# Reworked start-up: smaller and merged input pieces, relative-bias expansion as one stacked matmul, moved constant loads, gate work and first matmuls

A Trainium2 kernel in Tile, reviewed for correctness before it was run.

## The reference

~~~python
import math
import jax, jax.numpy as jnp
from jax import lax
import numpy as np
D_MODEL = 1024
BATCH = 1
SEQ = 256
DEPTH = 1
MLSTM_HEADS = 4
MLSTM_HEAD_DIM = 256
MLSTM_WIDTH = MLSTM_HEADS * MLSTM_HEAD_DIM
MLSTM_CONV = 4
MLSTM_CHUNK = 64
MOBA_HEADS = 8
MOBA_HEAD_DIM = 128
MOBA_WIDTH = MOBA_HEADS * MOBA_HEAD_DIM
MOBA_BLOCK = 256
MOBA_TOPK = 3
MOBA_Q_CHUNK = 32
NUM_BUCKETS = 32
REL_MAX_DISTANCE = 128
D_FF = 2816
FFN_CONV = 3
ALPHA = (2 * DEPTH) ** 0.25
BETA = (8 * DEPTH) ** -0.25
LN_EPS = 1e-5
SPLIT_SIZES = (MLSTM_WIDTH, MLSTM_WIDTH, MLSTM_WIDTH, MLSTM_WIDTH,
               MLSTM_HEADS, MLSTM_HEADS,
               MOBA_WIDTH, MOBA_WIDTH, MOBA_WIDTH,
               D_MODEL, D_MODEL)
N_IN = 4 * MLSTM_WIDTH + 2 * MLSTM_HEADS + 3 * MOBA_WIDTH + 2 * D_MODEL
MLSTM_V_START = 2 * MLSTM_WIDTH
MLSTM_F_START = 4 * MLSTM_WIDTH + MLSTM_HEADS
MOBA_V_START = 4 * MLSTM_WIDTH + 2 * MLSTM_HEADS + 2 * MOBA_WIDTH
kernel_name = "hybrid_mlstm_moba_convffn_deepnorm"
def _split_cols(t, sizes):
    idx, acc = [], 0
    for s in sizes[:-1]:
        acc += s
        idx.append(acc)
    return jnp.split(t, idx, axis=-1)
def layer_norm(x, g, b):
    xf = x.astype(jnp.float32)
    mu = xf.mean(-1, keepdims=True)
    var = jnp.square(xf - mu).mean(-1, keepdims=True)
    return ((xf - mu) * lax.rsqrt(var + LN_EPS) * g + b).astype(x.dtype)
def causal_dwconv(x, w):
    k, c = w.shape
    return lax.conv_general_dilated(
        x, w[:, None, :], window_strides=(1,), padding=((k - 1, 0),),
        dimension_numbers=("NWC", "WIO", "NWC"), feature_group_count=c)
def to_heads(t, h, d):
    b, s, _ = t.shape
    return t.reshape(b, s, h, d).transpose(0, 2, 1, 3)
def mlstm_chunkwise(q, k, v, i_pre, f_pre):
    B, H, S, Dh = q.shape
    L = MLSTM_CHUNK
    nc = S // L
    def chunks(t):
        return jnp.moveaxis(t.reshape(B, H, nc, L, *t.shape[3:]), 2, 0)
    qf = q.astype(jnp.float32)
    kf = k.astype(jnp.float32) * (Dh ** -0.5)
    vf = v.astype(jnp.float32)
    log_f = jax.nn.log_sigmoid(f_pre.astype(jnp.float32))
    log_i = i_pre.astype(jnp.float32)
    b_cum = jnp.cumsum(chunks(log_f), axis=-1)
    causal = jnp.tril(jnp.ones((L, L), dtype=bool))
    def step(carry, xs):
        C, n, m = carry
        q_c, k_c, v_c, b_c, li_c = xs
        d_intra = jnp.where(causal, b_c[..., :, None] - b_c[..., None, :] + li_c[..., None, :], -jnp.inf)
        inter = b_c + m[..., None]
        m_q = jnp.maximum(inter, d_intra.max(-1))
        w_inter = jnp.exp(inter - m_q)
        s = jnp.einsum("bhld,bhsd->bhls", q_c, k_c) * jnp.exp(d_intra - m_q[..., None])
        num = w_inter[..., None] * jnp.einsum("bhld,bhde->bhle", q_c, C) + jnp.einsum("bhls,bhse->bhle", s, v_c)
        den = w_inter * jnp.einsum("bhld,bhd->bhl", q_c, n) + s.sum(-1)
        h = num / jnp.maximum(jnp.abs(den), jnp.exp(-m_q))[..., None]
        b_last = b_c[..., -1]
        d_state = b_last[..., None] - b_c + li_c
        m_new = jnp.maximum(b_last + m, d_state.max(-1))
        w_prev = jnp.exp(b_last + m - m_new)
        w_k = jnp.exp(d_state - m_new[..., None])
        C = w_prev[..., None, None] * C + jnp.einsum("bhl,bhld,bhle->bhde", w_k, k_c, v_c)
        n = w_prev[..., None] * n + jnp.einsum("bhl,bhld->bhd", w_k, k_c)
        return (C, n, m_new), h
    init = (jnp.zeros((B, H, Dh, Dh), jnp.float32), jnp.zeros((B, H, Dh), jnp.float32),
            jnp.zeros((B, H), jnp.float32))
    _, h = lax.scan(step, init, (chunks(qf), chunks(kf), chunks(vf), b_cum, chunks(log_i)))
    return jnp.moveaxis(h, 0, 2).reshape(B, H, S, Dh)
def head_norm(h, gain):
    mu = h.mean(-1, keepdims=True)
    var = jnp.square(h - mu).mean(-1, keepdims=True)
    hn = (h - mu) * lax.rsqrt(var + LN_EPS)
    B, H, S, Dh = h.shape
    return hn.transpose(0, 2, 1, 3).reshape(B, S, H * Dh) * gain.astype(jnp.float32)
def t5_bucket(rel):
    n = jnp.maximum(rel, 0)
    max_exact = NUM_BUCKETS // 2
    nf = jnp.maximum(n, max_exact).astype(jnp.float32)
    large = max_exact + (jnp.log(nf / max_exact) / math.log(REL_MAX_DISTANCE / max_exact)
                         * (NUM_BUCKETS - max_exact)).astype(jnp.int32)
    large = jnp.minimum(large, NUM_BUCKETS - 1)
    return jnp.where(n < max_exact, n, large)
def moba_attention(q, k, v, rel_bias):
    B, H, S, Dh = q.shape
    nb = -(-S // MOBA_BLOCK)
    s_pad = nb * MOBA_BLOCK
    pad = ((0, 0), (0, 0), (0, s_pad - S), (0, 0))
    k_blocks = jnp.pad(k, pad).reshape(B, H, nb, MOBA_BLOCK, Dh)
    v_blocks = jnp.pad(v, pad).reshape(B, H, nb, MOBA_BLOCK, Dh)
    k_mean = k_blocks.astype(jnp.float32).mean(axis=3)
    topk = min(MOBA_TOPK, nb)
    scale = Dh ** -0.5
    qc = MOBA_Q_CHUNK
    blk_pos = jnp.arange(MOBA_BLOCK, dtype=jnp.int32)
    b_idx = jnp.arange(B)[:, None, None, None]
    h_idx = jnp.arange(H)[None, :, None, None]
    h_idx5 = jnp.arange(H)[None, :, None, None, None]
    def chunk(c):
        start = c * qc
        q_c = lax.dynamic_slice_in_dim(q, start, qc, axis=2)
        q_pos = start + jnp.arange(qc, dtype=jnp.int32)
        own = start // MOBA_BLOCK
        gate = jnp.einsum("bhqd,bhnd->bhqn", q_c.astype(jnp.float32), k_mean)
        gate = jnp.where(jnp.arange(nb) < own, gate, -jnp.inf)
        _, sel = lax.top_k(gate, topk)
        valid = jnp.arange(topk) < own
        k_sel = k_blocks[b_idx, h_idx, sel]
        v_sel = v_blocks[b_idx, h_idx, sel]
        k_pos = sel[..., None] * MOBA_BLOCK + blk_pos
        bias_sel = rel_bias[t5_bucket(q_pos[:, None, None] - k_pos), h_idx5].astype(jnp.float32)
        logit_sel = jnp.einsum("bhqd,bhqtkd->bhqtk", q_c, k_sel).astype(jnp.float32) * scale + bias_sel
        logit_sel = jnp.where(valid[:, None], logit_sel, -jnp.inf)
        k_own = lax.dynamic_index_in_dim(k_blocks, own, axis=2, keepdims=False)
        v_own = lax.dynamic_index_in_dim(v_blocks, own, axis=2, keepdims=False)
        rel_own = q_pos[:, None] - (own * MOBA_BLOCK + blk_pos)[None, :]
        bias_own = jnp.moveaxis(rel_bias[t5_bucket(rel_own)], -1, 0).astype(jnp.float32)
        logit_own = jnp.einsum("bhqd,bhkd->bhqk", q_c, k_own).astype(jnp.float32) * scale + bias_own
        logit_own = jnp.where(rel_own >= 0, logit_own, -jnp.inf)
        logits = jnp.concatenate([logit_sel.reshape(B, H, qc, topk * MOBA_BLOCK), logit_own], axis=-1)
        p = jax.nn.softmax(logits, axis=-1)
        p_sel = p[..., :topk * MOBA_BLOCK].reshape(B, H, qc, topk, MOBA_BLOCK).astype(v.dtype)
        p_own = p[..., topk * MOBA_BLOCK:].astype(v.dtype)
        return (jnp.einsum("bhqtk,bhqtkd->bhqd", p_sel, v_sel)
                + jnp.einsum("bhqk,bhkd->bhqd", p_own, v_own))
    outs = lax.map(chunk, jnp.arange(S // qc))
    return jnp.moveaxis(outs, 0, 2).reshape(B, H, S, Dh)
def hybrid_mixer(x, w_in, b_in, conv_qk, mlstm_norm, rel_bias, w_branch_a, w_branch_b, w_out):
    B, S, _ = x.shape
    proj = jnp.einsum("bsd,dn->bsn", x, w_in) + b_in
    q_m, k_m, v_m, o_m, i_m, f_m, q_b, k_b, v_b, g_a, g_b = _split_cols(proj, SPLIT_SIZES)
    qk = jax.nn.silu(causal_dwconv(jnp.concatenate([q_m, k_m], axis=-1), conv_qk))
    q_m, k_m = jnp.split(qk, 2, axis=-1)
    h_m = mlstm_chunkwise(to_heads(q_m, MLSTM_HEADS, MLSTM_HEAD_DIM),
                         to_heads(k_m, MLSTM_HEADS, MLSTM_HEAD_DIM),
                         to_heads(v_m, MLSTM_HEADS, MLSTM_HEAD_DIM),
                         i_m.transpose(0, 2, 1), f_m.transpose(0, 2, 1))
    y_a = (jax.nn.sigmoid(o_m.astype(jnp.float32)) * head_norm(h_m, mlstm_norm)).astype(x.dtype)
    h_b = moba_attention(to_heads(q_b, MOBA_HEADS, MOBA_HEAD_DIM),
                         to_heads(k_b, MOBA_HEADS, MOBA_HEAD_DIM),
                         to_heads(v_b, MOBA_HEADS, MOBA_HEAD_DIM), rel_bias)
    y_b = h_b.transpose(0, 2, 1, 3).reshape(B, S, MOBA_WIDTH)
    merged = (jax.nn.sigmoid(g_a) * jnp.einsum("bsw,wd->bsd", y_a, w_branch_a)
              + jax.nn.sigmoid(g_b) * jnp.einsum("bsw,wd->bsd", y_b, w_branch_b))
    return jnp.einsum("bsd,de->bse", merged, w_out)
def conv_gated_mlp(x, w_up, conv_ffn, w_down):
    u = causal_dwconv(jnp.einsum("bsd,df->bsf", x, w_up), conv_ffn)
    g, up = jnp.split(u, 2, axis=-1)
    return jnp.einsum("bsf,fd->bsd", jax.nn.silu(g) * up, w_down)
def setup_inputs(seed: int = 0) -> dict:
    key = jax.random.key(seed)
    ks = jax.random.split(key, 16)
    nrm = jax.random.normal
    x = nrm(ks[0], (BATCH, SEQ, D_MODEL), jnp.float32)
    col_scale = jnp.ones((N_IN,), jnp.float32)
    col_scale = col_scale.at[MLSTM_V_START:MLSTM_V_START + MLSTM_WIDTH].set(BETA)
    col_scale = col_scale.at[MOBA_V_START:MOBA_V_START + MOBA_WIDTH].set(BETA)
    w_in = nrm(ks[1], (DEPTH, D_MODEL, N_IN), jnp.float32) * (D_MODEL ** -0.5) * col_scale
    b_in = 0.02 * nrm(ks[2], (DEPTH, N_IN), jnp.float32)
    b_in = b_in.at[:, MLSTM_F_START:MLSTM_F_START + MLSTM_HEADS].add(
        jnp.linspace(3.0, 6.0, MLSTM_HEADS, dtype=jnp.float32))
    conv_qk = nrm(ks[3], (DEPTH, MLSTM_CONV, 2 * MLSTM_WIDTH), jnp.float32) * (MLSTM_CONV ** -0.5)
    mlstm_norm = 1.0 + 0.02 * nrm(ks[4], (DEPTH, MLSTM_WIDTH), jnp.float32)
    rel_bias = 0.1 * nrm(ks[5], (NUM_BUCKETS, MOBA_HEADS), jnp.float32)
    w_branch_a = nrm(ks[6], (DEPTH, MLSTM_WIDTH, D_MODEL), jnp.float32) * (MLSTM_WIDTH ** -0.5)
    w_branch_b = nrm(ks[7], (DEPTH, MOBA_WIDTH, D_MODEL), jnp.float32) * (MOBA_WIDTH ** -0.5)
    w_out = nrm(ks[8], (DEPTH, D_MODEL, D_MODEL), jnp.float32) * (D_MODEL ** -0.5) * BETA
    ln1_g = 1.0 + 0.02 * nrm(ks[9], (DEPTH, D_MODEL), jnp.float32)
    ln1_b = 0.02 * nrm(ks[10], (DEPTH, D_MODEL), jnp.float32)
    w_up = nrm(ks[11], (DEPTH, D_MODEL, 2 * D_FF), jnp.float32) * (D_MODEL ** -0.5)
    conv_ffn = nrm(ks[12], (DEPTH, FFN_CONV, 2 * D_FF), jnp.float32) * (FFN_CONV ** -0.5)
    w_down = nrm(ks[13], (DEPTH, D_FF, D_MODEL), jnp.float32) * (D_FF ** -0.5) * BETA
    ln2_g = 1.0 + 0.02 * nrm(ks[14], (DEPTH, D_MODEL), jnp.float32)
    ln2_b = 0.02 * nrm(ks[15], (DEPTH, D_MODEL), jnp.float32)
    return {"x": x, "w_in": w_in, "b_in": b_in, "conv_qk": conv_qk, "mlstm_norm": mlstm_norm,
            "rel_bias": rel_bias, "w_branch_a": w_branch_a, "w_branch_b": w_branch_b,
            "w_out": w_out, "ln1_g": ln1_g, "ln1_b": ln1_b, "w_up": w_up, "conv_ffn": conv_ffn,
            "w_down": w_down, "ln2_g": ln2_g, "ln2_b": ln2_b}
def reference(x, w_in, b_in, conv_qk, mlstm_norm, rel_bias, w_branch_a, w_branch_b, w_out,
              ln1_g, ln1_b, w_up, conv_ffn, w_down, ln2_g, ln2_b):
    for l in range(DEPTH):
        mix = hybrid_mixer(x, w_in[l], b_in[l], conv_qk[l], mlstm_norm[l], rel_bias,
                           w_branch_a[l], w_branch_b[l], w_out[l])
        x = layer_norm(ALPHA * x + mix, ln1_g[l], ln1_b[l])
        ffn = conv_gated_mlp(x, w_up[l], conv_ffn[l], w_down[l])
        x = layer_norm(ALPHA * x + ffn, ln2_g[l], ln2_b[l])
    return x
_drawn_inputs = setup_inputs
def setup_inputs(seed=0):
    import zlib
    import numpy as np
    out = dict(_drawn_inputs(seed))
    spreads = {}
    factors = {'mlstm_norm': 24.868,
     'rel_bias': 24.701,
     'ln1_g': 2.737,
     'ln1_b': 2.814,
     'ln2_g': 8.261,
     'ln2_b': 8.244}
    for name, (base, spread) in spreads.items():
        noise = np.random.default_rng([zlib.crc32(name.encode()), seed]).standard_normal(out[name].shape)
        drawn = base * np.exp(spread * noise) if base else spread * noise
        out[name] = __import__('jax').numpy.asarray(drawn.astype(out[name].dtype))
    for name, factor in factors.items():
        out[name] = (out[name] * factor).astype(out[name].dtype)
    return out
~~~

## The kernel before

This version passed the check below.

Parts that the change does not touch are left out, as marked.

~~~python
import math
from contextlib import ExitStack
import numpy as np
import concourse.bass as bass
import concourse.tile as tile
from concourse import mybir
from concourse._compat import with_exitstack
F32 = mybir.dt.float32
F32R = mybir.dt.float32r
BF16 = mybir.dt.bfloat16
AF = mybir.ActivationFunctionType
ALU = mybir.AluOpType
PSUM = bass.MemoryType.PSUM
DRAM = bass.MemoryType.DRAM
P = 128
S = 256
D = 1024
KT = D // P
NG = 4
D_FF = 2816
NF = D_FF // P
NB = 32
REL_MAX = 128
ALPHA = 2.0 ** 0.25
EPS = 1e-5
ATT_SCALE = 128.0 ** -0.5
NEG = -1.0e30
LTOE = 384
WCOLS = KT * 264 + 64
V_BQM, V_BKM, V_BQB, V_BKB, V_BVB, V_BGA, V_BGB = 0, 8, 16, 24, 32, 40, 48
V_CQK, V_NORM, V_LN1G, V_LN1B, V_CFF = 56, 120, 128, 136, 144
NV = V_CFF + 3 * 2 * NF
O_QM, O_KM, O_VM, O_O, O_I, O_F = 0, 1024, 2048, 3072, 4096, 4100
O_QB, O_KB, O_VB, O_GA, O_GB = 4104, 5128, 6152, 7176, 8200
# ... lines 35 to 47 left out
def shift(kind, i):
# ... lines 49 to 52 left out
    if kind == "dn":
        return 40
    return 0 if kind == "wo" else 16
class Kernel:
    def __init__(self, ctx, tc, wst, wif, xt, x, vec, rows, bif, rel, ident, onehot, out):
        self.ctx, self.tc, self.nc = ctx, tc, tc.nc
        self.wst, self.wif_d, self.xt_d, self.x_d, self.vec_d = wst, wif, xt, x, vec
        self.rows_d, self.bif_d, self.rel_d = rows, bif, rel
        self.ident_d, self.onehot_d, self.out = ident, onehot, out
        self.order = chunk_order()
        self.raw, self.w, self.extra, self.summed = {}, {}, {}, {}
        self.evac, self.side_pe, self.side_elem, self.mixed = {}, {}, {}, {}
    def load(self, s):
        if s >= len(self.order):
            return
        t = self.stream.tile([P, 2048], F32, tag="raw", name=f"raw{s}", bufs=3)
        self.nc.sync.dma_start(t, self.wst[s])
        self.raw[s] = t
    def split_into(self, wh, wl, raw):
        self.nc.scalar.copy(wh, raw)
        self.nc.vector.tensor_sub(wl, raw, wh.bitcast(F32))
    def split(self, s):
        for f in self.split_parts(s):
            f()
    def split_parts(self, s):
        if s >= len(self.order) or s in self.w:
            return []
        raw = self.raw.pop(s)
        if s in self.extra:
            wh, wl = self.extra.pop(s)
            a = 8
        else:
            wh = self.stream.tile([P, WCOLS], F32R, tag="wh", name=f"wh{s}", bufs=3)
            wl = self.stream.tile([P, WCOLS], F32R, tag="wl", name=f"wl{s}", bufs=3)
            a = shift(*self.order[s])
        e, z, n, _ = odd(*self.order[s])
        last = self.order[s][0] == "dn" and self.order[s][1] >= NF // 2 - 3
        wh, wl = (t[:, a - e:a + 2048 + z + 2 * last] for t in (wh, wl))
        edges = sorted({0, 256 if e else 0, 2048 if self.order[s][0] == "up" and self.order[s][1] >= 6 else 1024, 2048 - n, 2048})
        cuts = [(*(t[:, self.col(s, b):self.col(s, b) + d - b] for t in (wh, wl)), raw[:, b:d])
                for b, d in zip(edges, edges[1:])]
        self.w[s] = (wh, wl)
        if last:
            self.summed[self.order[s][1] - (NF // 2 - 3)] = s, raw
        return [lambda c=c: self.split_into(*c) for c in cuts]
    def row_sums(self, n):
        s, raw = self.summed[n]
        for k in range(2):
            self.nc.scalar.activation(self.st[0]["r"], raw[:, k * D:(k + 1) * D], AF.Copy,
                                      accum_out=self.sums[:, n, k, 0:1])
    def split_sums(self, n):
        s, _ = self.summed.pop(n)
        a = self.col(s, D)
        wh, wl = (bass.AP(t.tensor, t.offset + D, [list(t.ap[0]), [a, 2], [1, 2]]) for t in self.w[s])
        self.split_into(wh, wl, self.sums[:, n])
    def col(self, s, c):
        e, z, n, _ = odd(*self.order[s])
        return c + (e if c >= 256 else 0) + (z if c >= 2048 - n else 0)
    def mm3(self, ps, ah, al, bh, bl, start, stop, first=None, only=(0, 1, 2)):
        a = (ah if first is None else first, ah, al)
        b = (bh, bl, bh)
        for i in only:
            self.nc.tensor.matmul(ps, a[i], b[i], start=start and i == 0, stop=stop and i == 2)
    def mm_feat(self, s, ps, xh, xl, mid=None):
        wh, wl = self.w.pop(s)
        _, _, n, first = odd(*self.order[s])
        ks = list(range(KT))
        for i, j in enumerate((1, 0) if first and n == P else (0, 1)):
            if i and mid:
                mid()
            js = ks[-1:] + ks[:-1] if first and 256 - n <= j * P else ks
            for k in js:
                a = self.col(s, k * 256 + j * P)
                self.mm3(ps[:, j, :], wh[:, a:a + P], wl[:, a:a + P], xh[:, k, :], xl[:, k, :], k == js[0],
                         k == js[-1])
    def mm_tok(self, s, ps, xh, xl, toks=(0, 1), kouter=False, ks=range(KT), first=None, only=(0, 1, 2),
               ends=(0, KT - 1)):
        todo = [(k, t) for k in ks for t in toks] if kouter else [(k, t) for t in toks for k in ks]
        for k, t in todo:
            c = slice(t * P, (t + 1) * P)
            a = self.col(s, k * 256)
            wh, wl = (w[:, a:a + 256] for w in self.w[s])
            self.mm3(ps[t], xh[:, k, c], xl[:, k, c], wh, wl, k == ends[0], k == ends[1],
                     first if (k, t) == todo[0] else None, only)
    def ps_main(self, name):
        return self.psum.tile([P, 2, 256], F32, tag="mm", name=name, bufs=3)
    def ps_side(self, shape, name):
        return self.psum.tile(shape, F32, tag="sd", name=name, bufs=5)
    def run(self):
        tc, nc, ctx = self.tc, self.nc, self.ctx
        const = ctx.enter_context(tc.tile_pool(name="const", bufs=1))
        self.stream = ctx.enter_context(tc.tile_pool(name="stream", bufs=3))
        self.psum = ctx.enter_context(tc.tile_pool(name="psum", bufs=1, space=PSUM))
        dram = ctx.enter_context(tc.tile_pool(name="dram", bufs=1, space=DRAM))
        self.const = const
        ctx.enter_context(tc.manual_schedule())
        y_cm = tc.tile_pool(name="y", bufs=1, side="right")
        yp = y_cm.__enter__()
        mix_cm = tc.tile_pool(name="mix", bufs=1)
        mp = mix_cm.__enter__()
        self.yp, self.mp = yp, mp
        pre_cm = tc.tile_pool(name="pre", bufs=1)
        self.xp = xp = pre_cm.__enter__()
        warm = xp.tile([P, 512], BF16, name="warm")
        nc.vector.memset(warm, 0.0)
        wps = self.ps_side([P, 512], "warm_ps")
        for i in range(8):
            nc.tensor.matmul(wps, warm[:, :P], warm, start=True, stop=True)
        xraw = xp.tile([P, KT, S], F32, tag="xraw", name="xraw")
        xth = mp.tile([P, KT, S], F32R, name="xth")
        xtl = mp.tile([P, KT, S], F32R, name="xtl")
        self.xth, self.xtl = xth, xtl
        bo = xp.tile([P, D], F32, name="bo")
        self.bvm = mp.tile([P, D], F32, name="bvm")
        bif = xp.tile([P, 8], F32, name="bif")
        ident = const.tile([P, P], F32, name="ident")
        vec = const.tile([P, NV], F32, name="vec")
        rel = xp.tile([NB, 8], F32, name="rel")
        onehot = xp.tile([NB, LTOE], F32, name="onehot")
        self.wif = xp.tile([P, KT, 8], F32, name="wif")
        self.xfirst = mp.tile([P, P + 16], F32R, name="xfirst")[:, 16:]
        sga = yp.tile([P, KT, S], F32, name="sga")
        self.sg = {"ga": sga, "gb": yp.tile([P, KT, S], F32, name="sgb")}
        yah, yal = (yp.tile([P, KT * S + 64], F32R, name=n) for n in ("yah", "yal"))
        self.yah, self.yal = (t[:, 0:KT * S].rearrange("p (k s) -> p k s", k=KT) for t in (yah, yal))
        self.ybh = yp.tile([P, KT, S], F32R, name="ybh")
        self.ybl = yp.tile([P, KT, S], F32R, name="ybl")
        self.sigo = sigo = mp.tile([P, 2, D], F32, name="sigo")
        self.ident, self.vec = ident, vec
        raw = [self.stream.tile([P, 2048], F32, tag="raw", name=f"raw{s}", bufs=3) for s in range(2)]
        raw += [self.sg["gb"].rearrange("p k s -> p (k s)"), sigo.rearrange("p k s -> p (k s)")]
        whl = [tuple(self.stream.tile([P, WCOLS], F32R, tag=n, name=f"{n}{s}", bufs=3) for n in ("wh", "wl"))
               for s in (0, 2, 3)]
        whl.insert(1, tuple(t[:, 24:24 + KT * S] for t in (yah, yal)))
        whl[3] = tuple(t[:, 48:48 + KT * 264] for t in whl[3])
        brow = sga[0:1, :, :].rearrange("p k s -> p (k s)")
        dma = nc.sync.dma_start
        cut = [(k // 4, slice(k % 4 * 512, k % 4 * 512 + 512)) for k in range(KT)]
        pieces = {0: 1, 1: 1, 2: 1, 3: 1, 4: 2, 6: 2}
        for k, (s, c) in enumerate(cut):
            dma(xraw[:, k], self.xt_d[:, k])
            for t in (2, 3, s) if k < 2 else (2, s, 3):
                if t == s:
                    dma(raw[s][:, c], self.wst[s, :, c])
                elif k in pieces:
                    d = slice(k * 256, (k + pieces[k]) * 256)
                    dma(raw[t][:, d], self.wst[t, :, d])
                if t == 3 and k == 0:
                    dma(self.wif, self.wif_d)
            if k == 3:
                dma(brow.rearrange("p (a d) -> p a d", a=2), self.rows_d[0:2, :].unsqueeze(0))
                dma(bif, self.bif_d.to_broadcast([P, 8]))
        nc.gpsimd.partition_broadcast(bo, brow[:, 0:D])
        nc.gpsimd.partition_broadcast(self.bvm, brow[:, D:2 * D])
        for t, d in ((rel, self.rel_d), (onehot, self.onehot_d), (ident, self.ident_d), (vec, self.vec_d)):
            nc.gpsimd.dma_start(t, d)
        v3 = [t.rearrange("p (k f) -> p k f", k=KT) for t in whl[3]]
        for k, (s, c) in enumerate(cut):
            self.split_into(xth[:, k], xtl[:, k], xraw[:, k])
            if k == 0:
                nc.gpsimd.tensor_copy(self.xfirst, xth[:, 0, 0:P])
            n = pieces.get(k, 0)
            d = slice(k * 256, (k + n) * 256)
            if n:
                self.split_into(whl[2][0][:, d], whl[2][1][:, d], raw[2][:, d])
            if k >= 2:
                self.split_into(whl[s][0][:, c], whl[s][1][:, c], raw[s][:, c])
            if k == 0:
                self.split_into(v3[0][:, :, 256:264], v3[1][:, :, 256:264], self.wif)
            if n:
                self.split_into(*(t[:, k:k + n, 0:256] for t in v3),
                                raw[3][:, d].rearrange("p (k f) -> p k f", k=n))
            if k < 2:
                self.split_into(whl[s][0][:, c], whl[s][1][:, c], raw[s][:, c])
        rh, rl = (xp.tile([NB, 8], F32R, name=f"rel{n}") for n in "hl")
        oneh = self.ybl.rearrange("p k s -> p (k s)")[0:NB, 0:LTOE]
        self.split_into(rh, rl, rel)
        nc.scalar.copy(oneh, onehot)
        self.step_o(whl, bo)
        for s in range(4, 9):
            if s == 7:
                self.split(4)
            self.load(s)
        g = nc.gpsimd
        self.hl = {n: (mp.tile([P, 2, S], F32R, name=n + "h"), mp.tile([P, 2, S], F32R, name=n + "l"))
                   for n in ("qm", "km", "kb")}
        self.qb = [mp.tile([P, 2, P], d, name=f"qb{n}") for n, d in (("h", F32R), ("l", F32R), ("f", F32))]
        self.kbf = mp.tile([P, 2, P], F32, name="kbf")
        self.vb = [mp.tile([P, S], d, name=f"vb{n}") for n, d in (("h", F32R), ("l", F32R), ("f", F32))]
        self.vmh = mp.tile([P, 2, 258], F32R, name="vmh")
        self.vml = mp.tile([P, 2, 258], F32R, name="vml")
        g.memset(self.vmh[:, :, 256:258].bitcast(F32), 1.0)
        g.memset(self.vml[:, :, 256:258].bitcast(F32), 0.0)
        self.cbuf = mp.tile([P, 2, S + 3], F32, name="cbuf")
        g.memset(self.cbuf[:, :, 0:3], 0.0)
        self.nM = mp.tile([P, S], F32, name="nM")
        self.nMb = mp.tile([P, S], F32, name="nMb")
        self.toe = mp.tile([P, 2, S], F32, name="toe")
        self.cv = {n: mp.tile([P, 2, S], F32, name="cv" + n) for n in ("qm", "km")}
        self.ones4 = xp.tile([4, 2 * S], F32, name="ones4")
        g.memset(self.ones4[:, 0:S], 1.0)
        g.memset(self.ones4[:, S:2 * S], 0.0)
        self.mhalf = const.tile([P, 2], F32, name="mhalf")
        g.memset(self.mhalf, -0.5)
        N = len(self.order)
        self.start_g = {}
        for s, (kind, i) in enumerate(self.order):
            if kind == "qm":
                self.start_g[i] = s
        self.pst = {}
        self.rel_bias_expand((rh, rl), oneh)
        self.gates_schedule(bif)
        for gi in range(NG):
            self.group_schedule(gi)
        self.bands = [dram.tile([2, P * LTOE], F32, name=f"band{i}") for i in range(NG)]
        self.table = dram.tile([8, LTOE], F32, name="table")
        self.mrows = dram.tile([4, S], F32, name="mrows")
        att_cm = tc.tile_pool(name="att", bufs=1)
        post_cm = tc.tile_pool(name="post", bufs=1)
        mg_cm = tc.tile_pool(name="merged", bufs=1)
        ffn_cm = tc.tile_pool(name="ffn", bufs=1)
        ahead_cm = tc.tile_pool(name="ahead", bufs=1, side="right")
        first = {k: self.order.index((k, 0)) for k in ("wa", "wo", "up")}
        for f in self.side_pe.pop(3) + [self.gate_sums] + self.o_sums:
            f()
        self.split(5)
        for s, (kind, i) in list(enumerate(self.order))[4:]:
            if s == 10:
                pre_cm.__exit__(None, None, None)
                self.open_att(att_cm.__enter__())
            if s == first["wa"]:
# ... lines 284 to 288 left out
                self.mgh = mg.tile([P, KT, S], F32R, name="mgh")
                self.mgl = mg.tile([P, KT, S], F32R, name="mgl")
            if s == first["wo"]:
# ... lines 292 to 294 left out
                for j in range(2):
                    self.extra[first["up"] + j] = tuple(
                        zp.tile([P, 2112], F32R, name=f"ahead{n}{j}") for n in "hl")
            if s == first["up"]:
# ... lines 299 to 301 left out
                self.fp.tile([P, 24], F32, name="gap")
            late = s == first["up"]
            self.elem_work(s, [] if late else self.split_parts(s + 2))
            self.load(s + 5)
            if s in (first["wo"], first["wo"] + 1):
                self.split(s + 4)
            getattr(self, "step_" + kind)(s, i)
            for f in self.side_pe.pop(s, []):
                f()
            if late:
# ... lines 312 to 316 left out
    def elem_work(self, s, split=()):
        work = self.evac.pop(s - 1, [])
        work = (list(work) if isinstance(work, (list, tuple)) else [work]) + self.side_elem.pop(s, [])
        work = self.mixed.pop(s, lambda w: w)(work)
        split = list(split)
        for f in work:
            if f is not None:
                f()
            elif split:
                split.pop(0)()
        for f in split:
            f()
    def open_att(self, ap):
        self.ap = ap
        self.pt = [(ap.tile([P, 2, P], F32R, name=f"pth{i}"), ap.tile([P, 2, P], F32R, name=f"ptl{i}"),
                    ap.tile([P, P], F32, name=f"ptf{i}")) for i in range(2)]
    def copy_band(self, g):
        self.nc.gpsimd.dma_start(self.bands[g].rearrange("h (p c) -> h p c", p=P),
                                 self.table[2 * g:2 * g + 2, :].unsqueeze(1).to_broadcast([2, P, LTOE]))
    def load_band(self, g):
        src = self.bands[g][:, 127:127 + P * (LTOE - 1)].rearrange("h (p c) -> p h c", c=LTOE - 1)
        self.nc.gpsimd.dma_start(self.toe, src[:, :, 0:S])
    def step_o(self, whl, bo):
        nc = self.nc
        mm = nc.tensor.matmul
        banks = [[self.ps_side([P, 512], f"ps_o0{t}") for t in "ab"]]
        banks += [[t.rearrange("p a b -> p (a b)")[:, 0:n] for t in (self.ps_main(f"ps_o{c}a"),
                                                                   self.ps_side([P, 2, 256], f"ps_o{c}b"))]
                  for c, n in ((2, 256), (3, 264))]
        self.psg = banks[2]
        def rows(k):
            a, b = (t[:, k % 4 * 512:k % 4 * 512 + 512] for t in whl[k // 4])
            for i, n in ((1, 256), (2, 264), (0, 0)) if k < 2 else ((1, 256), (0, 0), (2, 264)):
                yield (banks[i], *((t[:, k * n:k * n + n] for t in whl[i + 1]) if i else (a, b)))
        for k in range(KT):
            def go(ps, x, w, start, stop):
                for t in range(2):
                    mm(ps[t], x[:, k, t * P:(t + 1) * P], w, start=start and k == 0, stop=stop and k == KT - 1)
            for ps, wh, wl in rows(k):
                go(ps, self.xth, wh, True, False)
                go(ps, self.xtl, wh, False, False)
                go(ps, self.xth, wl, False, True)
        cols = [slice(0, 512), slice(512, 768), slice(768, D)]
        def add(i, t):
            c = cols[i]
            nc.vector.tensor_add(self.sigo[:, t, c], banks[i][t][:, 0:c.stop - c.start], bo[:, c])
        def sig(i):
            so = self.sigo[:, :, cols[i]]
            nc.scalar.activation(so, so, AF.Sigmoid)
        self.o_sums = [lambda i=i, t=t: add(i, t) for i in (2, 1) for t in range(2)]
        self.evac[3] = [lambda t=t: add(0, t) for t in range(2)] + [None, None]
        self.side_elem.setdefault(5, []).extend([lambda i=i: sig(i) for i in range(3)])
    def step_conv(self, s, n, g):
        nc = self.nc
        ps = self.ps_main(f"ps_{n}{g}")
        self.mm_feat(s, ps, self.xth, self.xtl)
        vb = (V_BQM if n == "qm" else V_BKM) + 2 * g
        ct = (0 if n == "qm" else 8) + 2 * g
        buf, cv = self.cbuf, self.cv[n]
        vec = self.vec
        def tap(t, j):
            c = V_CQK + t * 16 + ct + j
            return vec[:, c:c + 1]
        def taps():
            for j in range(2):
                nc.scalar.activation(buf[:, j, 3:], ps[:, j, :], AF.Identity, bias=vec[:, vb + j:vb + j + 1])
            for j in range(2):
                nc.vector.tensor_scalar(cv[:, j, :], buf[:, j, 3:], tap(3, j), None, op0=ALU.mult)
            for t in (2, 1, 0):
                for j in range(2):
                    nc.vector.scalar_tensor_tensor(cv[:, j, :], buf[:, j, t:t + S], tap(t, j), cv[:, j, :],
                                                   op0=ALU.mult, op1=ALU.add)
        def act():
            for m in ("qm", "km"):
                nc.scalar.activation(self.cv[m], self.cv[m], AF.Silu)
            for m in ("qm", "km"):
                self.split_into(*self.hl[m], self.cv[m])
        self.evac[s] = [taps, None, None, act] if n == "km" else [taps]
    def step_qm(self, s, g, *a):
# ... lines 396 to 398 left out
    def step_qb(self, s, g, *a):
        ps = self.ps_main(f"ps_qb{g}")
        self.mm_feat(s, ps, self.xth, self.xtl)
        h, l, f = self.qb
        self.evac[s] = lambda: self.split_heads(ps, V_BQB + 2 * g, slice(P, S), h, l, f)
    def step_kb(self, s, g, *a):
        ps = self.ps_main(f"ps_kb{g}")
        self.mm_feat(s, ps, self.xth, self.xtl)
        h, l = self.hl["kb"]
        self.evac[s] = lambda: self.split_heads(ps, V_BKB + 2 * g, slice(0, S), h, l, self.kbf)
    def split_heads(self, ps, voff, part, h, l, f):
        nc = self.nc
        bias = [self.vec[:, voff + j:voff + j + 1] for j in range(2)]
        for j in range(2):
            nc.scalar.activation(h[:, j, :], ps[:, j, part], AF.Identity, bias=bias[j])
        for j in range(2):
            nc.scalar.activation(f[:, j, :], ps[:, j, 0:P], AF.Identity, bias=bias[j])
        for j in range(2):
            nc.vector.scalar_tensor_tensor(l[:, j, :], ps[:, j, part], bias[j], h[:, j, :].bitcast(F32),
                                           op0=ALU.add, op1=ALU.subtract)
    def step_vm(self, s, g, *a):
        nc = self.nc
        ps = self.ps_main(f"ps_vm{g}")
        self.mm_tok(s, [ps[:, 0, :], ps[:, 1, :]], self.xth, self.xtl, first=self.xfirst)
        tmp = self.mp.tile([P, 2, 256], F32, tag="vtmp", name=f"vtmp{g}")
        def add():
            row = self.bvm[:, g * 256:(g + 1) * 256].unsqueeze(1).to_broadcast([P, 2, 256])
            nc.vector.tensor_add(tmp, ps, row)
        def cut():
            self.split_into(self.vmh[:, :, 0:256], self.vml[:, :, 0:256], tmp)
        self.evac[s] = [add, cut]
    def step_vb(self, s, g, *a):
        nc = self.nc
        ps = self.ps_main(f"ps_vb{g}")
        self.mm_tok(s, [ps[:, 0, :], ps[:, 1, :]], self.xth, self.xtl)
        h, l, f = self.vb
        def evac():
            self.split_into(h, l, ps[:, 0, :])
            nc.scalar.copy(f, ps[:, 1, :])
        self.evac[s] = evac
    def step_gate(self, s, n, g, voff):
        nc = self.nc
        ps = self.ps_main(f"ps_{n}{g}")
        self.mm_feat(s, ps, self.xth, self.xtl)
        def evac():
            for j in range(2):
                b = self.vec[:, voff + 2 * g + j:voff + 2 * g + j + 1]
                nc.scalar.activation(self.sg[n][:, 2 * g + j, :], ps[:, j, :], AF.Identity, bias=b)
        self.evac[s] = evac
    def step_ga(self, s, g, *a):
        self.step_gate(s, "ga", g, V_BGA)
    def step_gb(self, s, g, *a):
        self.step_gate(s, "gb", g, V_BGB)
    def rel_bias_expand(self, rel, onehot):
        nc = self.nc
        st = {}
        def pe():
            ps = self.ps_side([8, LTOE], "ps_rel")
            for i, r in enumerate(rel):
                nc.tensor.matmul(ps, r, onehot, start=i == 0, stop=i == 1)
            st["ps"] = ps
        def elem():
            ev = self.xp.tile([8, LTOE], F32, name="ev")
            nc.vector.tensor_scalar(ev, st["ps"], 1.0 / ATT_SCALE, None, op0=ALU.mult)
            nc.vector.memset(ev[:, 256:LTOE], NEG)
            nc.gpsimd.dma_start(self.table, ev)
            self.copy_band(0)
            self.load_band(0)
        self.side_pe.setdefault(3, []).append(pe)
        self.side_elem.setdefault(4, []).append(elem)
    def gates_schedule(self, bif):
        nc, mp = self.nc, self.xp
        st = {}
        v = nc.vector
        def e0():
            gt = mp.tile([P, 2, 8], F32, name="gt")
# ... lines 475 to 477 left out
        def p0():
            ps = self.ps_side([4, 2, S], "ps_gt")
            for w in range(2):
                for t in range(2):
                    nc.tensor.transpose(ps[:, w, t * P:(t + 1) * P], st["gt"][:, t, 4 * w:4 * w + 4], self.ident)
            st["ps"] = ps
        def e1():
            ps = st["ps"]
            big = mp.tile([P, KT, S], F32, tag="xraw", name="gates")
            fs, t1, F, G, M, nFM, nM = (big[0:4, k, :] for k in range(7))
            v.tensor_copy(fs, ps[:, 1, :])
            v.scalar_tensor_tensor(t1, fs, -1.0, fs, op0=ALU.mult, op1=ALU.min)
            nc.scalar.activation(t1, t1, AF.Exp)
            nc.scalar.activation(t1, t1, AF.Ln, bias=1.0)
            st["g"] = fs, t1, F, G, M, nFM, nM
        def e1b():
            fs, t1, F, G, M, nFM, nM = st["g"]
            one = self.ones4[:, 0:S]
            v.scalar_tensor_tensor(fs, fs, 0.0, t1, op0=ALU.min, op1=ALU.subtract)
            v.tensor_tensor_scan(F, one, fs, 0.0, op0=ALU.mult, op1=ALU.add)
        def e1c():
            fs, t1, F, G, M, nFM, nM = st["g"]
            v.tensor_sub(G, st["ps"][:, 0, :], F)
            v.tensor_tensor_scan(M, self.ones4[:, S:2 * S], G, 0.0, op0=ALU.max, op1=ALU.max)
        def e1d():
            fs, t1, F, G, M, nFM, nM = st["g"]
            v.tensor_scalar(self.nM[0:4, :], M, -1.0, None, op0=ALU.mult)
            v.scalar_tensor_tensor(nFM, F, -1.0, M, op0=ALU.mult, op1=ALU.subtract)
            st.update(G=G, nFM=nFM)
            nc.sync.dma_start(self.mrows, self.nM[0:4, :])
        def p1():
            ps = self.ps_side([P, 2, 2, 4], "ps_gc")
            for w, n in enumerate(("G", "nFM")):
                for t in range(2):
                    nc.tensor.transpose(ps[:, w, t, :], st[n][:, t * P:(t + 1) * P], self.ident[0:4, 0:4])
            st["gc"] = ps
        def e2():
            self.gcol = self.const.tile([P, 2, 4], F32, name="gcol")
            self.floor = self.const.tile([P, 2, 4], F32, name="floor")
            nc.scalar.copy(self.gcol, st["gc"][:, 0])
            self.floor_exp = lambda: nc.scalar.activation(self.floor, st["gc"][:, 1], AF.Exp)
        b = self.start_g[0]
        self.gate_sums = e0
        self.side_pe.setdefault(b, []).append(p0)
        self.mixed[b + 1] = lambda w: w[0:1] + [None, None] + w[1:] + [e1]
        self.mixed[b + 2] = lambda w: w + [e1b, None, e1c, None, e1d]
        self.side_pe.setdefault(b + 5, []).append(p1)
        self.gate_cols = e2
    def group_schedule(self, g):
        nc = self.nc
        v, a = nc.vector, nc.scalar
        st = {}
        b = self.start_g[g]
        def row_m():
            nc.sync.dma_start(self.nMb, self.mrows[g:g + 1, :].to_broadcast([P, S]))
        def pe_s():
            qh, ql = self.hl["qm"]
            kh, kl = self.hl["km"]
            pss = self.ps_side([P, 2, S], f"pss{g}")
            for k in range(2):
                self.mm3(pss[:, 1, :], kh[:, k, 0:P], kl[:, k, 0:P], qh[:, k, :], ql[:, k, :], k == 0, k == 1)
            for k in range(2):
                nc.tensor.matmul(pss[:, 0, P:], self.cv["km"][:, k, P:], self.cv["qm"][:, k, P:],
                                 start=k == 0, stop=k == 1)
            st["pss"] = pss
        def el_w():
            if g == 0:
                self.gate_cols()
            wt = self.ap.tile([P, 3, P], F32, tag="wt", name=f"wt{g}")
# ... lines 547 to 552 left out
        def el_s():
            sp = st["wt"]
            src = st["pss"].rearrange("p t c -> p (t c)")[:, P:]
            v.scalar_tensor_tensor(sp.rearrange("p t c -> p (t c)"), src, 1.0 / 16.0,
                                   sp.rearrange("p t c -> p (t c)"), op0=ALU.mult, op1=ALU.mult)
            sph = self.ap.tile([P, 3, P], F32R, tag="sph", name=f"sph{g}")
            spl = self.ap.tile([P, 3, P], F32R, tag="spl", name=f"spl{g}")
# ... lines 560 to 574 left out
        def el_n1():
            mv = self.ap.tile([P, 2, 2], F32, tag="mv", name=f"mv{g}")
            den = self.ap.tile([P, 2], F32, tag="den", name=f"den{g}")
            scl = self.ap.tile([P, 2], F32, tag="scl", name=f"scl{g}")
            yt = self.ap.tile([P, 2, S], F32, tag="yt", name=f"yt{g}")
            bs = self.ap.tile([P, 2, 6], F32, tag="bs", name=f"bs{g}")
            n = st["n"]
            T = range(2)
# ... lines 583 to 593 left out
        def el_n1b():
            mv, den, scl, yt = st["nn"]
            n = st["n"]
            for t in range(2):
                v.scalar_tensor_tensor(yt[:, t, :], n[t][:, 0:S], mv[:, t, 0:1],
                                       self.sigo[:, t, g * S:(g + 1) * S], op0=ALU.subtract, op1=ALU.mult)
                if t == 0:
                    v.tensor_mul(scl, mv[:, :, 1], den)
# ... lines 602 to 610 left out
        def pe_y():
            psy = self.ps_side([P, 2, S], f"psy{g}")
            for j in range(2):
                for t in range(2):
                    nc.tensor.transpose(psy[:, j, t * P:(t + 1) * P], st["yt"][:, t, j * P:(j + 1) * P], self.ident)
            st["psy"] = psy
        def el_y():
            for j in range(2):
                c = 2 * g + j
                gain = self.vec[:, V_NORM + c:V_NORM + c + 1]
                a.activation(self.yah[:, c, :], st["psy"][:, j, :], AF.Copy, scale=gain)
                v.scalar_tensor_tensor(self.yal[:, c, :], st["psy"][:, j, :], gain, self.yah[:, c, :].bitcast(F32),
                                       op0=ALU.mult, op1=ALU.subtract)
        def pe_l(i):
            qh, ql, qf = self.qb
            kh, kl = self.hl["kb"]
            ps = self.ps_side([P, 2, S], f"psl{g}_{i}")
            self.mm3(ps[:, 1, :], qh[:, i, :], ql[:, i, :], kh[:, i, :], kl[:, i, :], True, True)
            nc.tensor.matmul(ps[:, 0, 0:P], qf[:, i, :], self.kbf[:, i, :], start=True, stop=True)
            st["l", i] = ps
        def el_l(i):
            h = 2 * g + i
            ps = st["l", i]
            lg = self.ap.tile([P, 3, P], F32, tag="lg", name=f"lg{h}", bufs=2)
            mx = self.ap.tile([P, 2], F32, tag="mx", name=f"mx{h}", bufs=2)
            sm = self.ap.tile([P, 2], F32, tag="sm", name=f"sm{h}", bufs=2)
            seg = ((lg[:, 0, :], ps[:, 0, 0:P], self.toe[:, i, P:2 * P]),
                   (lg[:, 1:3, :].rearrange("p t c -> p (t c)"), ps[:, 1, :], self.toe[:, i, :]))
            for t, (o, p, tb) in enumerate(seg):
                v.tensor_tensor_reduce(out=o, in0=p, in1=tb, scale=ATT_SCALE, scalar=-3.0e38, op0=ALU.add, op1=ALU.max,
                                       accum_out=mx[:, t:t + 1])
            v.tensor_scalar(mx, mx, -1.0, None, op0=ALU.mult)
            st["p", i] = lg
            st["m", i] = seg, mx, sm
        def el_e(i):
            seg, mx, sm = st["m", i]
            for t, (o, p, tb) in enumerate(seg):
                a.activation(o, o, AF.Exp, bias=mx[:, t:t + 1], accum_out=sm[:, t:t + 1])
        def el_l2(i):
            seg, mx, sm = st["m", i]
            v.reciprocal(sm, sm)
            for t, (o, p, tb) in enumerate(seg):
                v.tensor_scalar(o, o, sm[:, t:t + 1], None, op0=ALU.mult)
        def pe_t(i):
            ps = self.ps_side([P, 3, P], f"pst{g}_{i}")
            for k in range(3):
                nc.tensor.transpose(ps[:, k, :], st["p", i][:, k, :], self.ident)
            st["t", i] = ps
        def el_t(i):
            th, tl, tf = self.pt[i]
            ps = st["t", i]
            self.split_into(th, tl, ps[:, 0:2, :])
            a.copy(tf, ps[:, 2, :])
        def pe_o():
            ps = self.ps_side([P, 2, S], f"pso{g}")
            vh, vl, vf = self.vb
            for i in range(2):
# ... lines 668 to 711 left out
    def open_post(self, pp):
        nc = self.nc
        self.pp = pp
        self.xtok = pp.tile([P, 2, D], F32, name="xtok")
        nc.gpsimd.dma_start(self.xtok, self.x_d.rearrange("(t p) d -> p t d", p=P))
        self.load_ln_rows(0)
        self.x1 = pp.tile([P, 2, D], F32, name="x1")
        self.x1h = pp.tile([P, KT, S], F32R, name="x1h")
        self.x1l = pp.tile([P, KT, S], F32R, name="x1l")
    def load_ln_rows(self, i):
        self.lnrow = []
        for j in range(2):
            t = self.pp.tile([P, D], F32, tag=f"lnrow{j}", name=f"lnrow{i}{j}")
# ... lines 725 to 795 left out
    def ln_tiles(self, name):
        pp = self.pp
        return {"r": pp.tile([P, D], F32, tag="lnr", name="r" + name, bufs=2),
                "bs": pp.tile([P, 3, 6], F32, tag="lnbs", name="bs" + name, bufs=2),
                "mv": pp.tile([P, 2], F32, tag="lnmv", name="mv" + name, bufs=2),
                "rs": pp.tile([P, 1], F32, tag="lnrs", name="rs" + name, bufs=2), "n": 0}
# ... lines 802 to 840 left out
    def step_up(self, s, i, *a):
# ... lines 842 to 844 left out
        if i < 2:
# ... lines 846 to 861 left out
            tu = self.fp.tile([P, 2, 2, S], F32, name="tu")
            def copy():
                for j in range(2):
                    self.nc.scalar.copy(tu[:, j], self.pt_up[j])
# ... lines 866 to 885 left out
    def up_evac(self, i, get_ps):
# ... lines 887 to 891 left out
        def conv():
            ps = get_ps()
            cu = st["cu"] = pp.tile([P, 2, S], F32, tag="cu", name=f"cu{i}", bufs=3)
# ... lines 895 to 901 left out
        def gate():
            cu = st["cu"]
            hh = pp.tile([P, S], F32R, tag="hh", name=f"hh{i}", bufs=6)
            hl = pp.tile([P, S], F32R, tag="hlo", name=f"hl{i}", bufs=6)
# ... lines 906 to 917 left out
    def step_dn(self, s, d, *a):
        nc = self.nc
        if d == 0:
# ... lines 921 to 924 left out
            self.sums = self.fp.tile([P, 3, 2, 2], F32, name="sums")
            nc.gpsimd.memset(self.sums, 0.0)
            self.few = self.fp.tile([P, 8], F32, name="few")
# ... lines 928 to 983 left out
    def finish(self):
        nc, v, g, act = self.nc, self.nc.vector, self.nc.gpsimd, self.nc.scalar
        r, c = self.st[1]["r"], self.x1[:, 0, :]
        junk = self.fp.tile([P, 512], F32, name="junk")
# ... lines 988 to 1022 left out
_INS = ["wst", "wif", "xt", "x", "vec", "rows", "bif", "rel", "ident", "onehot"]
# ... lines 1024 to 1068 left out
def kernel(**inputs):
# ... lines 1070 to 1076 left out
    for name in _INS:
        a = np.ascontiguousarray(lay[name])
        arrays[f"in_{name}_dram"] = a
        args.append(nc.dram_tensor(f"in_{name}_dram", a.shape, mybir.dt.from_np(a.dtype), kind="ExternalInput").ap())
    args.append(nc.dram_tensor("out_0_dram", (1, S, D), F32, kind="ExternalOutput").ap())
# ... lines 1082 to 1086 left out
~~~

## The change

The change shortens the start of the kernel. It loads and splits the first 512-column piece of the first weight chunk in halves, merges later x pieces, and moves `vec` and `ident` onto the sync queue behind the first streamed chunk. The relative-bias table is expanded by one 64-row matmul: the rounded high part and the residual sit on two partition halves against a duplicated one-hot matrix. That work moves off the critical path by one step. The gate arithmetic is divided so that its vector part runs earlier, and a few first matmuls are given operands that are ready sooner.

~~~diff
--- before.py
+++ after.py
@@ -87,9 +87,9 @@
             a = shift(*self.order[s])
         e, z, n, _ = odd(*self.order[s])
         last = self.order[s][0] == "dn" and self.order[s][1] >= NF // 2 - 3
         wh, wl = (t[:, a - e:a + 2048 + z + 2 * last] for t in (wh, wl))
-        edges = sorted({0, 256 if e else 0, 2048 if self.order[s][0] == "up" and self.order[s][1] >= 6 else 1024, 2048 - n, 2048})
+        edges = sorted({0, 256 if e else 0, 512 if s == 4 else 0, 2048 if self.order[s][0] == "up" and self.order[s][1] >= 6 else 1024, 2048 - n, 2048})
         cuts = [(*(t[:, self.col(s, b):self.col(s, b) + d - b] for t in (wh, wl)), raw[:, b:d])
                 for b, d in zip(edges, edges[1:])]
         self.w[s] = (wh, wl)
         if last:
@@ -166,10 +166,10 @@
         self.bvm = mp.tile([P, D], F32, name="bvm")
         bif = xp.tile([P, 8], F32, name="bif")
         ident = const.tile([P, P], F32, name="ident")
         vec = const.tile([P, NV], F32, name="vec")
-        rel = xp.tile([NB, 8], F32, name="rel")
-        onehot = xp.tile([NB, LTOE], F32, name="onehot")
+        rel = xp.tile([2 * NB, 8], F32, name="rel")
+        onehot = xp.tile([2 * NB, S], F32, name="onehot")
         self.wif = xp.tile([P, KT, 8], F32, name="wif")
         self.xfirst = mp.tile([P, P + 16], F32R, name="xfirst")[:, 16:]
         sga = yp.tile([P, KT, S], F32, name="sga")
         self.sg = {"ga": sga, "gb": yp.tile([P, KT, S], F32, name="sgb")}
@@ -183,18 +183,22 @@
         raw += [self.sg["gb"].rearrange("p k s -> p (k s)"), sigo.rearrange("p k s -> p (k s)")]
         whl = [tuple(self.stream.tile([P, WCOLS], F32R, tag=n, name=f"{n}{s}", bufs=3) for n in ("wh", "wl"))
                for s in (0, 2, 3)]
         whl.insert(1, tuple(t[:, 24:24 + KT * S] for t in (yah, yal)))
-        whl[3] = tuple(t[:, 48:48 + KT * 264] for t in whl[3])
+        whl[2], whl[3] = (tuple(t[:, 48:48 + KT * 264] for t in whl[s]) for s in (2, 3))
         brow = sga[0:1, :, :].rearrange("p k s -> p (k s)")
         dma = nc.sync.dma_start
         cut = [(k // 4, slice(k % 4 * 512, k % 4 * 512 + 512)) for k in range(KT)]
         pieces = {0: 1, 1: 1, 2: 1, 3: 1, 4: 2, 6: 2}
+        def halves(k):
+            return [slice(0, 256), slice(256, 512)] if k == 0 else [slice(0, 512)]
         for k, (s, c) in enumerate(cut):
-            dma(xraw[:, k], self.xt_d[:, k])
+            if k in pieces:
+                dma(xraw[:, k:k + pieces[k]], self.xt_d[:, k:k + pieces[k]])
             for t in (2, 3, s) if k < 2 else (2, s, 3):
                 if t == s:
-                    dma(raw[s][:, c], self.wst[s, :, c])
+                    for h in halves(k):
+                        dma(raw[s][:, c][:, h], self.wst[s, :, c][:, h])
                 elif k in pieces:
                     d = slice(k * 256, (k + pieces[k]) * 256)
                     dma(raw[t][:, d], self.wst[t, :, d])
                 if t == 3 and k == 0:
@@ -203,17 +207,20 @@
                 dma(brow.rearrange("p (a d) -> p a d", a=2), self.rows_d[0:2, :].unsqueeze(0))
                 dma(bif, self.bif_d.to_broadcast([P, 8]))
         nc.gpsimd.partition_broadcast(bo, brow[:, 0:D])
         nc.gpsimd.partition_broadcast(self.bvm, brow[:, D:2 * D])
-        for t, d in ((rel, self.rel_d), (onehot, self.onehot_d), (ident, self.ident_d), (vec, self.vec_d)):
+        twice = (2, NB)
+        for t, d in ((rel, self.rel_d.unsqueeze(0).to_broadcast([*twice, 8])),
+                     (onehot, self.onehot_d[:, 0:S].unsqueeze(0).to_broadcast([*twice, S]))):
             nc.gpsimd.dma_start(t, d)
         v3 = [t.rearrange("p (k f) -> p k f", k=KT) for t in whl[3]]
         for k, (s, c) in enumerate(cut):
-            self.split_into(xth[:, k], xtl[:, k], xraw[:, k])
+            n = pieces.get(k, 0)
+            d = slice(k * 256, (k + n) * 256)
+            if n:
+                self.split_into(*(t[:, k:k + n] for t in (xth, xtl, xraw)))
             if k == 0:
                 nc.gpsimd.tensor_copy(self.xfirst, xth[:, 0, 0:P])
-            n = pieces.get(k, 0)
-            d = slice(k * 256, (k + n) * 256)
             if n:
                 self.split_into(whl[2][0][:, d], whl[2][1][:, d], raw[2][:, d])
             if k >= 2:
                 self.split_into(whl[s][0][:, c], whl[s][1][:, c], raw[s][:, c])
@@ -222,18 +229,24 @@
             if n:
                 self.split_into(*(t[:, k:k + n, 0:256] for t in v3),
                                 raw[3][:, d].rearrange("p (k f) -> p k f", k=n))
             if k < 2:
-                self.split_into(whl[s][0][:, c], whl[s][1][:, c], raw[s][:, c])
-        rh, rl = (xp.tile([NB, 8], F32R, name=f"rel{n}") for n in "hl")
-        oneh = self.ybl.rearrange("p k s -> p (k s)")[0:NB, 0:LTOE]
-        self.split_into(rh, rl, rel)
-        nc.scalar.copy(oneh, onehot)
+                for h in halves(k):
+                    self.split_into(whl[s][0][:, c][:, h], whl[s][1][:, c][:, h], raw[s][:, c][:, h])
+        both = xp.tile([2 * NB, 8], F32R, name="relhl")
+        oneh = self.ybl.rearrange("p k s -> p (k s)")[0:2 * NB, 0:S]
+        def rel_split():
+            nc.scalar.copy(both, rel)
+            nc.scalar.copy(oneh, onehot)
+            nc.vector.tensor_sub(both[NB:], rel[NB:], both[NB:].bitcast(F32))
         self.step_o(whl, bo)
         for s in range(4, 9):
             if s == 7:
                 self.split(4)
             self.load(s)
+            if s == 4:
+                dma(vec, self.vec_d)
+                dma(ident, self.ident_d)
         g = nc.gpsimd
         self.hl = {n: (mp.tile([P, 2, S], F32R, name=n + "h"), mp.tile([P, 2, S], F32R, name=n + "l"))
                    for n in ("qm", "km", "kb")}
         self.qb = [mp.tile([P, 2, P], d, name=f"qb{n}") for n, d in (("h", F32R), ("l", F32R), ("f", F32))]
@@ -259,9 +272,9 @@
         for s, (kind, i) in enumerate(self.order):
             if kind == "qm":
                 self.start_g[i] = s
         self.pst = {}
-        self.rel_bias_expand((rh, rl), oneh)
+        self.rel_bias_expand(both, oneh)
         self.gates_schedule(bif)
         for gi in range(NG):
             self.group_schedule(gi)
         self.bands = [dram.tile([2, P * LTOE], F32, name=f"band{i}") for i in range(NG)]
@@ -272,9 +285,9 @@
         mg_cm = tc.tile_pool(name="merged", bufs=1)
         ffn_cm = tc.tile_pool(name="ffn", bufs=1)
         ahead_cm = tc.tile_pool(name="ahead", bufs=1, side="right")
         first = {k: self.order.index((k, 0)) for k in ("wa", "wo", "up")}
-        for f in self.side_pe.pop(3) + [self.gate_sums] + self.o_sums:
+        for f in [self.gate_sums] + self.o_sums + [rel_split]:
             f()
         self.split(5)
         for s, (kind, i) in list(enumerate(self.order))[4:]:
             if s == 10:
@@ -346,15 +359,19 @@
         self.psg = banks[2]
         def rows(k):
             a, b = (t[:, k % 4 * 512:k % 4 * 512 + 512] for t in whl[k // 4])
             for i, n in ((1, 256), (2, 264), (0, 0)) if k < 2 else ((1, 256), (0, 0), (2, 264)):
-                yield (banks[i], *((t[:, k * n:k * n + n] for t in whl[i + 1]) if i else (a, b)))
+                if i or k:
+                    yield (banks[i], *((t[:, k * n:k * n + n] for t in whl[i + 1]) if i else (a, b)))
+                    continue
+                for h in (slice(0, 256), slice(256, 512)):
+                    yield [t[:, h] for t in banks[0]], a[:, h], b[:, h]
         for k in range(KT):
             def go(ps, x, w, start, stop):
                 for t in range(2):
                     mm(ps[t], x[:, k, t * P:(t + 1) * P], w, start=start and k == 0, stop=stop and k == KT - 1)
-            for ps, wh, wl in rows(k):
-                go(ps, self.xth, wh, True, False)
+            for i, (ps, wh, wl) in enumerate(rows(k)):
+                go(ps, self.xth, wh, i < 3, False)
                 go(ps, self.xtl, wh, False, False)
                 go(ps, self.xth, wl, False, True)
         cols = [slice(0, 512), slice(512, 768), slice(768, D)]
         def add(i, t):
@@ -429,9 +446,9 @@
         self.evac[s] = [add, cut]
     def step_vb(self, s, g, *a):
         nc = self.nc
         ps = self.ps_main(f"ps_vb{g}")
-        self.mm_tok(s, [ps[:, 0, :], ps[:, 1, :]], self.xth, self.xtl)
+        self.mm_tok(s, [ps[:, 0, :], ps[:, 1, :]], self.xth, self.xtl, first=self.xfirst if g == NG - 1 else None)
         h, l, f = self.vb
         def evac():
             self.split_into(h, l, ps[:, 0, :])
             nc.scalar.copy(f, ps[:, 1, :])
@@ -452,21 +469,19 @@
     def rel_bias_expand(self, rel, onehot):
         nc = self.nc
         st = {}
         def pe():
-            ps = self.ps_side([8, LTOE], "ps_rel")
-            for i, r in enumerate(rel):
-                nc.tensor.matmul(ps, r, onehot, start=i == 0, stop=i == 1)
-            st["ps"] = ps
+            st["ps"] = ps = self.ps_side([8, S], "ps_rel")
+            nc.tensor.matmul(ps, rel, onehot, start=True, stop=True)
         def elem():
             ev = self.xp.tile([8, LTOE], F32, name="ev")
-            nc.vector.tensor_scalar(ev, st["ps"], 1.0 / ATT_SCALE, None, op0=ALU.mult)
-            nc.vector.memset(ev[:, 256:LTOE], NEG)
+            nc.vector.tensor_scalar(ev[:, 0:S], st["ps"], 1.0 / ATT_SCALE, None, op0=ALU.mult)
+            nc.vector.memset(ev[:, S:LTOE], NEG)
             nc.gpsimd.dma_start(self.table, ev)
             self.copy_band(0)
             self.load_band(0)
-        self.side_pe.setdefault(3, []).append(pe)
-        self.side_elem.setdefault(4, []).append(elem)
+        self.side_pe.setdefault(4, []).append(pe)
+        self.side_elem.setdefault(5, []).append(elem)
     def gates_schedule(self, bif):
         nc, mp = self.nc, self.xp
         st = {}
         v = nc.vector
@@ -486,11 +501,13 @@
             big = mp.tile([P, KT, S], F32, tag="xraw", name="gates")
             fs, t1, F, G, M, nFM, nM = (big[0:4, k, :] for k in range(7))
             v.tensor_copy(fs, ps[:, 1, :])
             v.scalar_tensor_tensor(t1, fs, -1.0, fs, op0=ALU.mult, op1=ALU.min)
+            st["g"] = fs, t1, F, G, M, nFM, nM
+        def e1a():
+            t1 = st["g"][1]
             nc.scalar.activation(t1, t1, AF.Exp)
             nc.scalar.activation(t1, t1, AF.Ln, bias=1.0)
-            st["g"] = fs, t1, F, G, M, nFM, nM
         def e1b():
             fs, t1, F, G, M, nFM, nM = st["g"]
             one = self.ones4[:, 0:S]
             v.scalar_tensor_tensor(fs, fs, 0.0, t1, op0=ALU.min, op1=ALU.subtract)
@@ -518,9 +535,9 @@
             self.floor_exp = lambda: nc.scalar.activation(self.floor, st["gc"][:, 1], AF.Exp)
         b = self.start_g[0]
         self.gate_sums = e0
         self.side_pe.setdefault(b, []).append(p0)
-        self.mixed[b + 1] = lambda w: w[0:1] + [None, None] + w[1:] + [e1]
+        self.mixed[b + 1] = lambda w: w[0:1] + [e1, None, None] + w[1:] + [e1a]
         self.mixed[b + 2] = lambda w: w + [e1b, None, e1c, None, e1d]
         self.side_pe.setdefault(b + 5, []).append(p1)
         self.gate_cols = e2
     def group_schedule(self, g):
@@ -624,10 +641,16 @@
         def pe_l(i):
             qh, ql, qf = self.qb
             kh, kl = self.hl["kb"]
             ps = self.ps_side([P, 2, S], f"psl{g}_{i}")
+            def own():
+                nc.tensor.matmul(ps[:, 0, 0:P], qf[:, i, :], self.kbf[:, i, :], start=True, stop=True)
+            first = g == NG - 1 and i == 0
+            if first:
+                own()
             self.mm3(ps[:, 1, :], qh[:, i, :], ql[:, i, :], kh[:, i, :], kl[:, i, :], True, True)
-            nc.tensor.matmul(ps[:, 0, 0:P], qf[:, i, :], self.kbf[:, i, :], start=True, stop=True)
+            if not first:
+                own()
             st["l", i] = ps
         def el_l(i):
             h = 2 * g + i
             ps = st["l", i]
~~~

## The check

The check is the build for the chip, then a run in the instruction-level simulator with its race detector on. The run must end, and the outputs must be finite and agree with the reference within bounds. The ways it can end:

A. it passes
B. a data race: two accesses to the same memory (SBUF, PSUM or DRAM) that nothing orders, a PSUM bank conflict among them
C. a semaphore race: a wait that different increments can meet, or an increment or clear that is not ordered with a wait and can change what the wait sees
D. deadlock or hang: instructions wait on each other for ever, whether the build finds the cycle, the simulator stops, or the run times out
E. NaN or inf turns up in an output or on the way
F. wrong values: finite, but they differ from the reference by more than the check allows
G. a read of memory that was never written or still holds another tile's data, or an access out of bounds
H. the build refuses the kernel: no space, an operand or instruction that the hardware rules do not allow, or a check of the builder such as low-precision accumulation
I. the chip stops the program with an error

## The review, before the run

**PSUM accumulation in `step_o`.** This is the riskiest numeric change. At k=0 the rows are bank 1, bank 2, bank 0 columns 0:256, then bank 0 columns 256:512. `go(ps, self.xth, wh, i < 3, False)` sets start on the first three only.
- Each `ps_o0` tile is [P, 512] F32, which is 2 KiB and exactly one bank. The start on the left half clears the written-bits of the whole bank, as the Trainium skill's "PSUM — Partial Sum Buffer" describes.
- The right half's first matmul, without start, therefore overwrites. Its next two accumulate.
- From k=1 the 512-wide matmuls add to both halves.
- A start on the fourth row would have cleared the left half's bits and lost its k=0 sum. The condition avoids that.
- All 128 partitions are written, so no quadrant is left out.

**Stacked relative bias.** `rel` is [64, 8] and `onehot` is [64, 256], each holding its source twice.
- ACT rounds all 64 rows into `both`. DVE then replaces rows 32:64 with `rel - both`, in place, with both inputs starting in quadrant 1.
- The matmul with K=64 gives hi + lo, the same sum as the former two matmuls.
- Both operands are written as F32R, as before.
- Dropping columns 256:384 is safe. `ev[:, S:LTOE]` is set to NEG, and `ev[:, 0:S]` covers the rest.

**DMA shapes.** `rel` [64, 8] is filled from `rel_d.unsqueeze(0).to_broadcast([2, 32, 8])`, and `onehot` likewise. Element counts match, 512 and 16384, and flat order gives the right duplication. The SBUF side keeps partitions in dim 0 alone. The ranks differ, however, while every other DMA shown has equal shapes on its two sides. If the builder compares shapes, it refuses here. This place deserves the least trust.

**Order of `pe` and `elem`.** `side_pe[3]` held only `pe`, and the start-up list no longer pops it.
- `rel_split` runs before `split(5)` on ACT and DVE. `pe` runs after step 4, and `elem` in `elem_work(5)`.
- `self.table` and `self.bands` exist by then.
- `elem` is registered before any group work, so it comes ahead of group items at step 5 when they are appended. The hidden schedule would have to read the table at step 4 to break this, which is unlikely.

**Gate split.** `e1` now follows `taps`. It reads `ps_gt`, which `p0` wrote after the previous step's matmuls. It sets `st["g"]` before `e1a`, and `e1b` comes a step later. The `xraw` slot that `gates` takes is free once the x splits end.

**Slots and queues.**
- `sd` has five slots: warm, o0a, o0b, o2b, o3b. `ps_rel` and `ps_gt` then reuse freed ones. The adds in `o_sums` and `evac[3]` stand ahead of anything that waits on those slots.
- `raw4` takes the third raw slot at once, so `vec` and `ident` queue behind nothing that blocks. `load(7)` still follows `split(4)`.
- PE waits on `rel_split`, which waits only on step_o sums and two early gpsimd DMAs. No cycle appears.

**x pieces.** `pieces` covers 0, 1, 2, 3, 4–5 and 6–7. DMA and split use the same ranges, and k=5 and k=7 are covered by the pieces at 4 and 6.

**Offsets.** `whl[2]` now spans 48:2160 of 2176 columns, and only 2048 are used. The extra edge 512 for s=4 lies in a region where `col` adds a constant, so the cut stays contiguous.

**`step_vb` with `xfirst`.** The first pair is (k=0, t=0), and `xfirst` is a copy of `xth[:, 0, 0:P]`. It lives in the same pool as `xth`.

**`pe_l` reorder.** `own` is a closed group. The later start clears bits, not data, and nothing accumulates onto `own` afterwards.

**Numerics.** Sums are regrouped only in the bias table, which is harmless.

Chances: A 74%, B 2%, C 1%, D 3%, E 2%, F 4%, G 3%, H 10%, I 1%.

Forecast: A

## The result

The version passed the check. It also gave the right result on a Trainium2 chip.

## Which parts matter

Each of these was run through the same check:

- the change without its part at lines 91 to 187 (from `edges = sorted({0, 256 if e else 0, 2048 if self.order[s][0] == "up" a`) of the kernel before: was refused by the build ("AssertionError: in_.size() = 512, out.size() = 256 in_.shape = (2, 32, 8), out.shape = (32, 8) /   line 1106, in kernel: tile_hybrid_layer(tc, *args) /   line 1033, in tile_hybrid_layer: Kernel(ctx, tc, *args).run()")
- the change without its part at lines 490 to 629 (from `nc.scalar.activation(t1, t1, AF.Exp)`) of the kernel before: passed the check

## Why

The full version passed, so what follows is why each risky place holds. The two reduced runs settle only two points. The rest comes from reading the code and is marked "not run" where it concerns a slip.

**One PSUM bank filled in two halves.** At k=0, `step_o` now writes bank 0 as columns 0:256 and then 256:512. The start flag is given by `go(ps, self.xth, wh, i < 3, False)`.
- The rows at k=0 are number 0 (bank 1), 1 (bank 2), 2 (left half of bank 0) and 3 (right half). Each entry of `banks`, a pair of tiles with one PSUM bank per token half, therefore gets exactly one row with start, which issues one start in each of the two banks.
- A `ps_o0` tile is [P, 512] F32, one whole 2 KiB bank. The left half's start clears the written-bits of the right half too, so the right half's first matmul overwrites and its next two add.
- From k=1 the 512-wide matmuls carry no start and add to both halves.
- The slip would be to leave `True` in place of `i < 3`. The right half's start would clear the left half's bits, and the k=1 matmul would overwrite the left half's k=0 sum. On the chip that would give finite wrong values (not run).

**The stacked bias table.** `nc.scalar.copy(both, rel)` rounds all 64 rows. `nc.vector.tensor_sub(both[NB:], rel[NB:], both[NB:].bitcast(F32))` then turns rows 32:64 into the residual.
- Against a one-hot matrix held twice, one K=64 matmul yields high plus residual, as two accumulating matmuls did before.
- This needs the second copy of the data on partitions 32:64. Both DVE inputs start at partition 32.
- Loading only one copy would leave rows 32:64 unwritten (not run).

**The duplicating DMA.** The source is `self.rel_d.unsqueeze(0).to_broadcast([*twice, 8])`, shape (2, 32, 8), and the destination is [64, 8].
- With the tile declarations of the first part put back, the build refused: "in_.size() = 512, out.size() = 256".
- The full version passes with the same source shape and 512 elements on each side. A difference of rank alone is therefore accepted here, and the larger tiles are required by the larger source.

**Narrowed columns.** Only columns 0:S of the table come from the matmul. `nc.vector.memset(ev[:, S:LTOE], NEG)` fills the rest, so all of `ev` is written before the DMA to `self.table`.

**Moved work and waits.** In code order come the `step_o` matmuls, `split(4)`, the sums, `rel_split`, and then the bias matmul after step 4.
- `split(4)` may wait for a `wh` slot that `step_o` reads. `step_o` needs nothing from `split(4)`, so no cycle closes.
- `vec` and `ident` stand right after `load(4)`, which takes the free third `raw` slot.

**Gate split and the `pe_l` order.** The version without this part also passed, so the result does not depend on it. In the new order `st["g"]` is set in `e1` before `e1a` reads it. In `pe_l`, for the last group's first head, the `own` matmul is a closed group issued before the later start, which clears bits and not data.

**Not settled.** No run isolates the `step_o` split, the merged x pieces, the use of `xfirst` in `step_vb` or the moved loads. The lines that define the chunk order are not printed. Nothing shown measures whether the change is faster.

## On a chip

This version also gave the right result on a Trainium2 chip, which confirms that run without making it a guarantee of timing-dependent behaviour. By the Trainium skill's "PSUM — Partial Sum Buffer", the chip keeps the written-bit per 32-partition quadrant and column. The code's `step_o` outputs cover all 128 partitions, so that coarser grain makes no difference there.

## The review in hindsight

The forecast was right. One step it rested on was counting the rows at k=0 and reading `i < 3` as one starting row per bank: "A start on the fourth row would have cleared the left half's bits and lost its k=0 sum."

The review gave its least trust to the DMA with different ranks and left it open: "If the builder compares shapes, it refuses here." The reduced run's message reports a mismatch of sizes, and equal sizes at different ranks passed, so that doubt is closed by a run and not by the reading.

One wording was loose. The loads of `rel` and `onehot` were called "two early gpsimd DMAs", yet on gpsimd they stand after two `partition_broadcast` calls that need `brow`. The wait is longer than the review suggests, but no cycle follows. `rel_split` also stands after `split(4)` in code order, which the review did not list among its waits.

## What to carry to other kernels

When one accumulating matmul is cut into column pieces of the same PSUM bank whose accumulation groups are open at once, list the pieces in issue order and give the start flag to the first alone; the skill's "PSUM — Partial Sum Buffer" says a start clears the bits of the whole bank on the 32-partition quadrants that its output touches, so check also that the first piece covers every quadrant the later pieces write. When a DMA source is widened by a broadcast, compare element counts with the destination tile: here unequal counts were refused by the build, and equal counts at different ranks were accepted. Change the tile's declaration and the DMA together.
